# Latent attention and sliding-window attention layers with projections, gates and normalisation

A Trainium2 kernel in raw Bass, and a series of changes to it. Each change is traced through the code, then its result is given.

Every large product splits its operands into a high and a low float32r part, and `product` adds three matmuls into one PSUM bank. In `phase_compress`, SP loads fourteen weight tiles through the slots of `w_raw`; Pool copies each into `w_hi`, and the Vector engine subtracts that copy to make `w_lo`. For each of four chunks of 512 rows, the Tensor engine transposes `x_rows` into two PSUM banks, the Scalar and Vector engines write `x_hi` and `x_lo`, and fourteen output tiles follow. The first five tiles are squared, summed and normalised, the sixth is rotated, and the last eight pass through Silu as gates. Only semaphore counts order the engines and the DMAs: `w_split` frees a weight slot, `x_split` frees a transpose bank, and `consts_in` covers `ident` and `gain`.

## The inputs

The reference program's inputs, by name, type and shape:

~~~text
x: float32 [1, 2048, 1024]
w_in_a: float32 [1, 1024, 1728]
q_norm_a: float32 [1, 384]
kv_norm_a: float32 [1, 256]
w_uq_a: float32 [1, 384, 1536]
w_ukv_a: float32 [1, 256, 2048]
w_o_a: float32 [1, 1024, 1024]
w_kv_shared: float32 [1024, 256]
w_in_b: float32 [1, 1024, 2048]
sinks_b: float32 [1, 16]
w_o_b: float32 [1, 1024, 1024]
rel_bias_table: float32 [32, 16]
ln_gain: float32 [2, 1024]
ln_bias: float32 [2, 1024]
~~~

## The kernel

This version passes the check below. Parts that the changes do not touch are left out, as marked.

~~~python
import math
from contextlib import ExitStack
import numpy as np
import concourse.bass as bass
from concourse import mybir
F32 = mybir.dt.float32
F32R = mybir.dt.float32r
ALU = mybir.AluOpType
ACT = mybir.ActivationFunctionType
AX = mybir.AxisListType
P = 128
D = 1024
S = 2048
KD = D // P
CH = 512
NCH = S // CH
RT = CH // P
EPS = 1e-5
Q_LORA, KV_LORA, ROPE, NOPE, VD, HA = 384, 256, 64, 128, 128, 8
QT, KT = Q_LORA // P, KV_LORA // P
CT = QT + KT
GATE0 = Q_LORA + KV_LORA + ROPE
def r(ap):
    return ap.bitcast(F32)
def wait_apart(eng, sem, count, passed):
    eng.wait_ge(sem, count)
    eng.sem_inc(passed, 1)
def product(nc, out, wh, wl, ah, al, first, last):
    nc.tensor.matmul(out, wh, ah, start=first, stop=False)
    nc.tensor.matmul(out, wh, al, start=False, stop=False)
    return nc.tensor.matmul(out, wl, ah, start=False, stop=last)
def phase_compress(nc, x, w_in, gains, rope_table, ident_in, c_norm, k_rot, gate):
    NT = CT + 1 + D // P
    NG = D // P
    with nc.cleanup_on_exit(), ExitStack() as ctx:
        sb = lambda name, shape, dt=F32: ctx.enter_context(nc.sbuf_tensor(name, shape, dt))
        ps = lambda name: ctx.enter_context(nc.psum_tensor(name, [P, CH], F32))
        sem = lambda name: nc.alloc_semaphore(name)
        w_hi = sb("w_hi", [P, NT, KD, P], F32R)
        w_lo = sb("w_lo", [P, NT, KD, P], F32R)
        w_raw = sb("w_raw", [P, 2, KD, P])
        x_rows = sb("x_rows", [P, RT, D])
        x_hi = sb("x_hi", [P, KD, CH], F32R)
        x_lo = sb("x_lo", [P, KD, CH], F32R)
        c_raw = sb("c_raw", [P, CT, CH])
        sq = sb("sq", [P, CH])
        sq_hi = sb("sq_hi", [P, 2, CH], F32R)
        sq_lo = sb("sq_lo", [P, 2, CH], F32R)
        rms = sb("rms", [P, 2, CH])
        table = sb("table", [P, CH])
        rot = sb("rot", [64, 3, CH])
        gate_out = sb("gate_out", [P, 2, CH])
        gain = sb("gain", [P, CT])
        eps = sb("eps", [P, 1])
        ident = sb("ident", [P, P])
        ones = sb("ones", [P, P], F32R)
        ps_t = [ps(f"ps_t{i}") for i in range(2)]
        ps_c = [ps(f"ps_c{i}") for i in range(2)]
        ps_g = [ps(f"ps_g{i}") for i in range(2)]
        ps_s = [ps(f"ps_s{i}") for i in range(2)]
        consts_in = sem("consts_in")
        w_in_sem = [sem("w_loaded0"), sem("w_loaded1")]
        w_hi_done, w_split = sem("w_hi_done"), sem("w_split")
        consts_set = sem("consts_set")
        x_loaded, table_loaded = sem("x_loaded"), sem("table_loaded")
        xt_done, x_hi_done, x_split = sem("xt_done"), sem("x_hi_done"), sem("x_split")
        tile_done = sem("tile_done")
        sq_done, sq_split, ssq_done = sem("sq_done"), sem("sq_split"), sem("ssq_done")
        c_copied, gate_done, rms_done = sem("c_copied"), sem("gate_done"), sem("rms_done")
        rot_parts, rot_done, rinv_done, c_done = sem("rot_parts"), sem("rot_done"), sem("rinv_done"), sem("c_done")
        c_stored, rot_stored = sem("c_stored"), sem("rot_stored")
        gate_stored = [sem("gate_stored0"), sem("gate_stored1")]
        block = ctx.enter_context(nc.Block())
        @block.sync
        def _(sp):
            sp.dma_start(ident[:, :], ident_in).then_inc(consts_in, 16)
            sp.dma_start(gain[:, :], gains).then_inc(consts_in, 16)
            def load_x(c):
                for t in range(RT):
                    sp.dma_start(x_rows[:, t, :], x[bass.ds(c * CH + t * P, P), :]).then_inc(x_loaded, 16)
                sp.dma_start(table[:, :], rope_table[:, bass.ds(c * CH, CH)]).then_inc(table_loaded, 16)
            load_x(0)
            for n in range(NT):
                if n >= 2:
                    sp.wait_ge(w_split, n - 1)
                dst = w_raw[:, n % 2, :, :]
                if n < CT:
                    pieces = [(0, n * P, P)]
                elif n == CT:
                    c0, h = Q_LORA + KV_LORA, ROPE // 2
                    pieces = [(0, c0, ROPE), (ROPE, c0 + h, h), (ROPE + h, c0, h)]
                else:
                    pieces = [(0, GATE0 + (n - CT - 1) * P, P)]
                for to, at, wide in pieces:
                    sp.dma_start(dst[:, :, to:to + wide],
                                 w_in[:, at:at + wide].rearrange("(k p) n -> p k n", p=P)).then_inc(w_in_sem[n % 2], 16)
            def store(c, more):
                def store_gate(g):
                    sp.wait_ge(gate_done, c * NG + g + 1)
                    sp.dma_start(gate[g, :, bass.ds(c * CH, CH)], gate_out[:, g % 2, :])\
                        .then_inc(gate_stored[g % 2], 16)
                sp.wait_ge(rot_done, c + 1)
                sp.dma_start(k_rot[:, bass.ds(c * CH, CH)], rot[:, 2, :]).then_inc(rot_stored, 16)
                if more:
                    sp.wait_ge(xt_done, c * KD + KD)
                    load_x(c + 1)
                for g in range(3):
                    store_gate(g)
                for t in range(CT):
                    sp.wait_ge(c_done, c * CT + t + 1)
                    sp.dma_start(c_norm[t, :, bass.ds(c * CH, CH)], c_raw[:, t, :]).then_inc(c_stored, 16)
                for g in range(3, NG):
                    store_gate(g)
            with sp.Fori(0, NCH - 1) as c:
                store(c, True)
            store(NCH - 1, False)
            sp.wait_ge(c_stored, 16 * CT * NCH)
            sp.wait_ge(rot_stored, 16 * NCH)
            for q in gate_stored:
                sp.wait_ge(q, 16 * NG // 2 * NCH)
        @block.gpsimd
        def _(pool):
            pool.memset(r(ones[:, :]), 1.0).then_inc(consts_set, 1)
            pool.memset(eps[:, :], EPS).then_inc(consts_set, 1)
            landed = [0, 0]
            for n in range(NT):
                landed[n % 2] += 48 if n == CT else 16
                pool.wait_ge(w_in_sem[n % 2], landed[n % 2])
                pool.tensor_copy(w_hi[:, n, :, :], w_raw[:, n % 2, :, :]).then_inc(w_hi_done, 1)
        @block.tensor
        def _(pe):
            def sum_squares(c, t):
                which, first, last = (0, 0, QT - 1) if t < QT else (1, QT, CT - 1)
                pe.wait_ge(sq_split, c * CT + t + 1)
                if t == 0:
                    pe.wait_ge(rms_done, c * 2)
                nc.tensor.matmul(ps_s[which][:, :], ones[:, :], sq_hi[:, t % 2, :], start=t == first, stop=False)
                nc.tensor.matmul(ps_s[which][:, :], ones[:, :], sq_lo[:, t % 2, :], start=False,
                                 stop=t == last).then_inc(ssq_done, 1)
            pe.wait_ge(consts_in, 32)
            pe.wait_ge(consts_set, 2)
            with pe.Fori(0, NCH) as c:
                pe.wait_ge(x_loaded, c * (16 * RT) + 16 * RT)
                for k in range(KD):
                    if k >= 2:
                        pe.wait_ge(x_split, c * KD + k - 1)
                    for t in range(RT):
                        last = nc.tensor.transpose(ps_t[k % 2][:, t * P:(t + 1) * P],
                                                   x_rows[:, t, k * P:(k + 1) * P], ident[:, :])
                    last.then_inc(xt_done, 1)
                for n in range(NT):
                    bank = ps_c[n % 2] if n <= CT else ps_g[n % 2]
                    if n == 0:
                        pe.wait_ge(c_copied, c * (CT + 1))
                    elif 2 <= n <= CT:
                        pe.wait_ge(c_copied, c * (CT + 1) + n - 1)
                    elif n == CT + 1:
                        pe.wait_ge(gate_done, c * NG)
                    elif n > CT + 2:
                        pe.wait_ge(gate_done, c * NG + n - CT - 2)
                    pe.wait_ge(w_split, n + 1)
                    for k in range(KD):
                        if n == 0:
                            pe.wait_ge(x_split, c * KD + k + 1)
                        last = product(nc, bank[:, :], w_hi[:, n, k, :], w_lo[:, n, k, :], x_hi[:, k, :],
                                       x_lo[:, k, :], k == 0, k == KD - 1)
                    last.then_inc(tile_done, 1)
                    if 2 <= n < CT + 2:
                        sum_squares(c, n - 2)
        @block.scalar
        def _(act):
            act.wait_ge(consts_set, 2)
            with act.Fori(0, NCH) as c:
                act.wait_ge(tile_done, c * NT)
                for k in range(KD):
                    act.wait_ge(xt_done, c * KD + k + 1)
                    nc.scalar.activation(x_hi[:, k, :], ps_t[k % 2][:, :], ACT.Copy).then_inc(x_hi_done, 1)
                for n in range(CT):
                    act.wait_ge(tile_done, c * NT + n + 1)
                    act.wait_ge(sq_split, c * CT + n)
                    if n < 2:
                        act.wait_ge(ssq_done, c * CT)
                    else:
                        act.wait_ge(ssq_done, c * CT + n - 1)
                    nc.scalar.activation(sq[:, :], ps_c[n % 2][:, :], ACT.Square)
                    nc.scalar.activation(sq_hi[:, n % 2, :], ps_c[n % 2][:, :], ACT.Square).then_inc(sq_done, 1)
                for g in range(NG):
                    n = CT + 1 + g
                    act.wait_ge(tile_done, c * NT + n + 1)
                    if g < 2:
                        act.wait_ge(gate_stored[g % 2], c * (8 * NG))
                    else:
                        act.wait_ge(gate_stored[g % 2], c * (8 * NG) + 16 * (g // 2))
                    nc.scalar.activation(gate_out[:, g % 2, :], ps_g[n % 2][:, :], ACT.Silu).then_inc(gate_done, 1)
                    if g == 1:
                        act.wait_ge(ssq_done, c * CT + CT)
                        act.wait_ge(c_done, c * CT)
                        for i, wide in ((0, Q_LORA), (1, KV_LORA)):
                            nc.scalar.activation(rms[:, i, :], ps_s[i][:, :], ACT.Sqrt, bias=eps[:, 0:1],
                                                 scale=1.0 / wide).then_inc(rms_done, 1)
        @block.vector
        def _(dve):
            dve.wait_ge(consts_in, 32)
            def weight_low(n):
                dve.wait_ge(w_hi_done, n + 1)
                nc.vector.tensor_tensor(w_lo[:, n, :, :], w_raw[:, n % 2, :, :], r(w_hi[:, n, :, :]),
                                        ALU.subtract).then_inc(w_split, 1)
            def chunk(c, weights=False):
                for k in range(KD):
                    dve.wait_ge(x_hi_done, c * KD + k + 1)
                    nc.vector.tensor_tensor(x_lo[:, k, :], ps_t[k % 2][:, :], r(x_hi[:, k, :]),
                                            ALU.subtract).then_inc(x_split, 1)
                dve.wait_ge(c_stored, c * (16 * CT))
                for n in range(CT):
                    if weights:
                        weight_low(2 * n + 2)
                        weight_low(2 * n + 3)
                    dve.wait_ge(sq_done, c * CT + n + 1)
                    nc.vector.tensor_tensor(sq_lo[:, n % 2, :], sq[:, :], r(sq_hi[:, n % 2, :]),
                                            ALU.subtract).then_inc(sq_split, 1)
                    nc.vector.tensor_copy(c_raw[:, n, :], ps_c[n % 2][:, :]).then_inc(c_copied, 1)
                if weights:
                    for n in range(2 * CT + 2, NT):
                        weight_low(n)
                dve.wait_ge(tile_done, c * NT + CT + 1)
                dve.wait_ge(table_loaded, c * 16 + 16)
                dve.wait_ge(rot_stored, c * 16)
                bank = ps_c[CT % 2]
                nc.vector.tensor_tensor(rot[:, 0, :], bank[0:64, :], table[0:64, :], ALU.mult).then_inc(rot_parts, 1)
                nc.vector.tensor_tensor(rot[:, 1, :], bank[64:128, :], table[64:128, :], ALU.mult).then_inc(c_copied, 1)
                dve.wait_ge(rot_parts, c + 1)
                dve.wait_ge(c_copied, c * (CT + 1) + CT + 1)
                nc.vector.tensor_tensor(rot[:, 2, :], rot[:, 0, :], rot[:, 1, :], ALU.add).then_inc(rot_done, 1)
                dve.wait_ge(rms_done, c * 2 + 2)
                nc.vector.reciprocal(rms[:, :, :], rms[:, :, :]).then_inc(rinv_done, 1)
                dve.wait_ge(rinv_done, c + 1)
                for n in range(CT):
                    nc.vector.scalar_tensor_tensor(out=c_raw[:, n, :], in0=c_raw[:, n, :], scalar=gain[:, n:n + 1],
                                                   in1=rms[:, int(n >= QT), :], op0=ALU.mult,
                                                   op1=ALU.mult).then_inc(c_done, 1)
            weight_low(0)
            weight_low(1)
            chunk(0, weights=True)
            with dve.Fori(1, NCH) as c:
                chunk(c)
NEG = -1e30
NQC = NCH
NOPE_W, ROPE_W = NOPE, 2 * ROPE
QW = NOPE_W + ROPE_W
SLOTS = 20
KB = 5
TB = 2
LAG = 2
QL = 2
EARLY2 = 3
EARLY = 3
HELD = 3
def mla_plan():
    start = [("k", 0), ("q", 0), ("ql", 0), ("qt", 0), ("qa", 0), ("qb", 0)] + [("s", 0, i, 0) for i in range(RT)]
    start += [("v", 0), ("k", 1), ("v", 1), ("k", 2), ("k", 3)]
    steps = [("vt", 0), ("v", 2), ("vt", 1), ("v", 3), ("q", 1), ("vt", 2), ("ql", 1), ("vt", 3), ("qt", 1), ("qa", 1)]
    held = []
    for g in range(NQC):
        kts = RT * (g + 1)
        pv = [[("t", g, kt)] for kt in range(LAG)]
        pv += [[("t", g, kt + LAG), ("pv", g, kt)] for kt in range(kts - LAG)]
# ... lines 267 to 295 left out
def mla_slots(start, body):
    order = [(0, st) for st in start] + body + [(1 + d, st) for d, st in body]
    number = [st for d, st in body if d == 0 and st[0] in ("t", "vt")]
    last, after = {}, {}
    for d, st in order:
        if st[0] == "s" and st[3] == st[1]:
            for kb in range(st[1] + 1):
                at = slot(st[1], st[2], kb)
                assert last.get(at) != "full"
                after[d, st[1], st[2], kb], last[at] = last.get(at), "full"
        elif st[0] == "t":
            for i in range(RT):
# ... lines 308 to 314 left out
def phase_mla(nc, c_norm, k_rot, gate, w_uq, w_ukv, rope_table, ident_in, gated):
    START, BODY = mla_plan()
    STEPS = START + [st for ahead, st in BODY if not ahead]
    AFTER = mla_slots(START, BODY)
    SCALE = float(NOPE + ROPE) ** -0.5
# ... lines 320 to 325 left out
    UNIT = {u: n for n, u in enumerate(units)}
    HIGHS = [u for u in units if u[0] in ("k", "qn")]
    NU = len(units)
    short = (KB - 1) * (KB - NU % KB if NU % KB else 0)
    BANK = [n % (KB - 1) for n in range(short)] + [n % KB for n in range(NU - short)]
    USE = [BANK[:n].count(BANK[n]) for n in range(NU)]
    USES = [BANK.count(b) for b in range(KB)]
    turns = [st for st in STEPS if st[0] in ("t", "vt")]
    TURN = {t: n for n, t in enumerate(turns)}
    NTU = len(turns)
    PVS = [st for st in STEPS if st[0] == "pv"]
    PV = {t: n for n, t in enumerate(PVS)}
    NPV = len(PVS)
    PT = {("t", p[1], p[2]): n for n, p in enumerate(PVS)}
    AT = [CT * (NCH - 1 - c) for c in range(NCH)]
    BLOCKS = NQC * RT
    def walk(eng, step, split=None):
        for st in START:
            if split and st[0] == "k":
                split(st[1])
            step(0, st)
# ... lines 347 to 352 left out
    with nc.cleanup_on_exit(), ExitStack() as ctx:
        sb = lambda name, shape, dt=F32: ctx.enter_context(nc.sbuf_tensor(name, shape, dt))
        ps = lambda name: ctx.enter_context(nc.psum_tensor(name, [P, CH], F32))
        sem = lambda name: nc.alloc_semaphore(name)
# ... lines 357 to 382 left out
        ps_o = ps("ps_o")
        consts_in = sem("consts_in2")
        c_loaded = [sem(f"c_loaded{i}") for i in range(NCH)]
        kr_loaded, kr_hi_done, kr_split = sem("kr_loaded"), sem("kr_hi_done"), sem("kr_split")
# ... lines 387 to 404 left out
        def block_no(g, i):
            return g * RT + i
        def tiles_before(g, i):
            return RT * g * (g + 1) // 2 + i * (g + 1)
        @block.sync
        def _(sp):
            def load_head(h):
                sp.dma_start(uq_raw[:, :, 0:NOPE + ROPE],
                             w_uq[:, bass.ds(h * (NOPE + ROPE), NOPE + ROPE)].rearrange("(k p) n -> p k n", p=P))\
                    .then_inc(uq_loaded, 16)
                for to, at in ((NOPE + ROPE, NOPE + ROPE // 2), (NOPE + ROPE + ROPE // 2, NOPE)):
                    sp.dma_start(uq_raw[:, :, to:to + ROPE // 2],
                                 w_uq[:, bass.ds(h * (NOPE + ROPE) + at, ROPE // 2)].rearrange("(k p) n -> p k n", p=P))\
                        .then_inc(uq_loaded, 16)
                sp.dma_start(ukv_raw[:, :, :],
# ... lines 420 to 425 left out
            sp.dma_start(go[0:ROPE, :, :], k_rot.rearrange("p (a n) -> p a n", a=4)).then_inc(kr_loaded, 16)
            sp.dma_start(table[:, :], rope_table).then_inc(consts_in, 16)
            sp.dma_start(ident[:, :], ident_in).then_inc(consts_in, 16)
            sp.wait_ge(kr_split, 1)
            def head(h, more):
# ... lines 431 to 454 left out
        def _(pool):
            def split_weights(h):
                pool.wait_ge(uq_loaded, h * 48 + 48)
                wait_apart(pool, ukv_loaded, h * 16 + 16, passed)
                pool.tensor_copy(ukv_hi[:, :, :], ukv_raw[:, :, :]).then_inc(uq_hi_done, 1)
                pool.tensor_copy(uq_hi[:, :, :], uq_raw[:, :, :]).then_inc(uq_hi_done, 1)
                pool.wait_ge(uq_hi_done, h * 2 + 2)
                pool.tensor_tensor(ukv_lo[:, :, :], ukv_raw[:, :, :], r(ukv_hi[:, :, :]), ALU.subtract)
                pool.tensor_tensor(uq_lo[:, :, :], uq_raw[:, :, :], r(uq_hi[:, :, :]), ALU.subtract).then_inc(w_ready, 1)
            def normalise(h, g, i):
                b = block_no(g, i)
                wait_apart(pool, rinv_done, h * BLOCKS + b + 1, passed)
                for kb in range(g + 1):
                    tile = prob[:, slot(g, i, kb), :]
                    pool.tensor_scalar(tile, tile, rinv[:, b % 2:b % 2 + 1], 1.0, ALU.mult, ALU.mult).then_inc(norm_done, 1)
            def step(h, st):
                if st[0] == "s" and st[3] == st[1]:
                    normalise(h, st[1], st[2])
            split_weights(0)
            for st in START:
                step(0, st)
            with pool.Fori(0, HA - 1) as h:
                for ahead, st in BODY:
                    step(h + 1 if ahead else h, st)
                    if st == ("q", NQC - 1):
                        pool.wait_ge(unit_done, h * NU + UNIT["qr", NQC - 1] + 1)
                        split_weights(h + 1)
            for ahead, st in BODY:
                if not ahead:
                    step(HA - 1, st)
        @block.tensor
        def _(pe):
            pe.wait_ge(consts_in, 32)
            def claim(h, unit):
                n = UNIT[unit]
# ... lines 490 to 495 left out
            def step(h, st):
# ... lines 497 to 517 left out
                elif st[0] == "s":
                    _, g, i, kb = st
                    if (g, i, kb) == (0, 0, 0):
                        pe.wait_ge(kr_split, 1)
                    if i == 0 and kb == 0:
                        evacuated(pe, h, ("qn", g))
                        pe.wait_ge(q_rot, h * NQC + g + 1)
                    if i == 0 and kb == g:
                        evacuated(pe, h, ("k", g))
                    out = claim(h, st)
                    wide = CH if kb < g else max(2 * P, (i + 1) * P)
                    keys = slice(kb * CH, kb * CH + wide)
                    rows = slice(i * P, (i + 1) * P)
                    o = out[:, 0:wide]
                    nc.tensor.matmul(o, q_hi[:, rows], k_hi[:, keys], start=True, stop=False)
                    nc.tensor.matmul(o, q_hi[:, rows], k_lo[:, keys], start=False, stop=False)
# ... lines 534 to 565 left out
        def _(act):
# ... lines 567 to 575 left out
            def step(h, st):
                def hi(unit, dst):
                    act.wait_ge(unit_done, h * NU + UNIT[unit] + 1)
                    copy(dst, bank[BANK[UNIT[unit]]][:, :]).then_inc(unit_hi, 1)
                if st[0] == "k":
                    hi(st, k_hi[:, st[1] * CH:(st[1] + 1) * CH])
# ... lines 582 to 594 left out
                elif st[0] == "vt" or st[0] == "t":
                    n = TURN[st]
                    act.wait_ge(turned, h * NTU + n + 1)
                    if st[0] == "vt":
                        dst = v_hi[:, st[1] * RT:(st[1] + 1) * RT, :].rearrange("p a n -> p (a n)")
                        copy(dst, ps_t[n % TB][:, :]).then_inc(turn_hi, 1)
                    else:
                        p = PT[st]
                        j0 = max(0, st[2] - RT * st[1])
                        act.wait_ge(pv_done, h * NPV + (p - LAG if p > LAG else 0))
                        copy(pt_hi[:, p % (LAG + 1), j0 * P:], ps_t[n % TB][:, j0 * P:]).then_inc(turn_hi, 1)
                elif st[0] == "s" and st[3] == st[1]:
                    _, g, i, _ = st
                    b = block_no(g, i)
                    act.wait_ge(neg_done, h * BLOCKS + b + 1)
                    act.wait_ge(rinv_done, h * BLOCKS + (b - 1 if b >= 2 else 0))
                    for kb in range(g + 1):
                        n = UNIT["s", g, i, kb]
                        wide = CH if kb < g else (i + 1) * P
                        back, count = AFTER[g, i, kb]
                        if back == 0:
                            act.wait_ge(turned, h * NTU + count)
                        elif g == 0 and not isinstance(h, int):
                            act.wait_ge(turned, h * NTU - NTU + count)
                        nc.scalar.activation(prob[:, slot(g, i, kb), 0:wide], bank[BANK[n]][:, 0:wide], ACT.Exp,
                                             bias=nmax[:, b % 2:b % 2 + 1], scale=SCALE,
                                             accum_out=sums[:, b % 2, kb:kb + 1]).then_inc(bank_free[BANK[n]], 1)
            walk(act, step, high_part)
        @block.vector
        def _(dve):
            dve.wait_ge(consts_in, 32)
            def low_part(c):
                cols = slice(c * CH, (c + 1) * CH)
# ... lines 628 to 637 left out
            def step(h, st):
                def lo(unit, dst, hi_):
                    n = UNIT[unit]
                    dve.wait_ge(unit_hi, h * len(HIGHS) + HIGHS.index(unit) + 1)
                    nc.vector.tensor_tensor(dst, bank[BANK[n]][:, :], r(hi_), ALU.subtract)\
                        .then_inc(bank_free[BANK[n]], 1)
                def sum_block(h, g, i):
# ... lines 645 to 674 left out
                elif st[0] == "s":
                    _, g, i, kb = st
                    b, n = block_no(g, i), UNIT[st]
                    out = bank[BANK[n]]
                    wide = CH if kb < g else (i + 1) * P
                    dve.wait_ge(unit_done, h * NU + n + 1)
                    if kb == g:
                        nc.vector.memset(out[0:P // 2, wide - P // 2:wide], NEG).then_inc(masked, 1)
                        dve.wait_ge(masked, h * BLOCKS + b + 1)
                    nc.vector.reduce_max(mx[:, b % 2, kb:kb + 1], out[:, 0:wide], AX.X).then_inc(max_done, 1)
                    if kb == g:
                        dve.wait_ge(max_done, h * tiles_before(NQC, 0) + tiles_before(g, i) + g + 1)
# ... lines 687 to 716 left out
DEPTH = 2
ALPHA = (2 * DEPTH) ** 0.25
KVW = 128
WB = 4
HN = D // CH
def phase_out(nc, tag, gated, w_o, res, gain_row, bias_row, ident_in, rows_out, shared=None):
    with nc.cleanup_on_exit(), ExitStack() as ctx:
        sb = lambda name, shape, dt=F32: ctx.enter_context(nc.sbuf_tensor(name + tag, shape, dt))
        ps = lambda name: ctx.enter_context(nc.psum_tensor(name + tag, [P, CH], F32))
        sem = lambda name: nc.alloc_semaphore(name + tag)
# ... lines 727 to 763 left out
        TPR = KD // RT
        BEHIND = {0: (), 1: (), 2: (0, 1), 3: (2,)}
# ... lines 766 to 769 left out
        def _(sp):
            def load_g(c):
                sp.dma_start(g_raw[:, :, :], gated[:, :, bass.ds(c * CH, CH)].rearrange("k p n -> p k n")).then_inc(g_loaded, 16)
            def load_x(c, t):
                sp.dma_start(x_rows[:, t % 2, :], res[bass.ds(c * CH + t * P, P), :]).then_inc(x_loaded[t % 2], 16)
            for k in range(KD):
                if k == 1:
                    load_g(0)
                if k >= WB:
                    sp.wait_ge(w_split, k - WB + 1)
                sp.dma_start(w_raw[:, k % WB, :], w_o[k * P:(k + 1) * P, :]).then_inc(w_loaded[k % WB], 16)
                if k == KD - 1:
                    load_x(0, 0)
                    load_x(0, 1)
                    for dst, src in ((gain, gain_row), (bias, bias_row)):
                        sp.dma_start(dst, src.partition_broadcast(P)).then_inc(consts_in, 16)
                    sp.dma_start(ident[:, :], ident_in).then_inc(consts_in, 16)
            if shared:
                for j in range(2):
# ... lines 789 to 799 left out
            def chunk(c, more):
                for t in range(RT):
                    sp.wait_ge(row_done, c * RT + t + 1)
                    sp.dma_start(rows_out[bass.ds(c * CH + t * P, P), :], y_rows[:, t % 2, :]).then_inc(row_stored[t % 2], 16)
                    if t + 2 < RT:
                        load_x(c, t + 2)
                    elif more:
                        load_x(c + 1, t + 2 - RT)
                    if t == 0 and more:
                        sp.wait_ge(g_split, c * KD + KD)
                        load_g(c + 1)
                    if shared and t == 0 and not is_first(c):
                        store_shared(c - 1)
# ... lines 813 to 824 left out
        def _(pool):
            pool.memset(eps[:, :], EPS).then_inc(eps_set, 1)
            if shared:
                pool.wait_ge(kv_loaded, 32)
                pool.tensor_copy(kv_hi[:, :, :, :], kv_raw[:, :, :, :]).then_inc(kv_hi_done, 1)
                pool.wait_ge(kv_hi_done, 1)
                pool.tensor_tensor(kv_lo[:, :, :, :], kv_raw[:, :, :, :], r(kv_hi[:, :, :, :]), ALU.subtract).then_inc(kv_split, 1)
        @block.tensor
        def _(pe):
            def transpose_rows(c, t):
                if is_first(c) and t == 0:
                    pe.wait_ge(consts_in, 48)
                pe.wait_ge(row_done, c * RT + t + 1)
                for b in range(TPR):
# ... lines 839 to 861 left out
            def chunk(c):
                for t in range(RT):
                    for n in range(HN):
                        u = t * HN + n
                        if u >= 4 or not is_first(c):
                            pe.wait_ge(half_added, c * (RT * HN) + u - 3)
                        for k in range(KD):
                            if u == 0:
                                pe.wait_ge(w_split, k + 1)
                                pe.wait_ge(g_split, c * KD + k + 1)
                            rows, cols = slice(t * P, (t + 1) * P), slice(n * CH, (n + 1) * CH)
                            last = product(nc, ps_y[u % 4][:, :], g_hi[:, k, rows], g_lo[:, k, rows],
                                           wo_hi[:, k, cols], wo_lo[:, k, cols], k == 0, k == KD - 1)
                        last.then_inc(half_done, 1)
                    if shared and t == 0 and not is_first(c):
                        keys_and_values(c - 1)
                    if shared:
                        for before in BEHIND[t]:
                            transpose_rows(c, before)
# ... lines 881 to 886 left out
        def _(act):
            copy = lambda out, in_: nc.scalar.activation(out, in_, ACT.Copy)
            act.wait_ge(eps_set, 1)
            def gated_high(c):
# ... lines 891 to 893 left out
                for k in range(KD):
                    if is_first(c):
                        act.wait_ge(w_loaded[k % WB], 16 * (k // WB + 1))
                        copy(wo_hi[:, k, :], w_raw[:, k % WB, :]).then_inc(w_hi_done, 1)
                    copy(g_hi[:, k, :], g_raw[:, k, :]).then_inc(g_hi_done, 1)
            def turn_high(c, t):
# ... lines 900 to 915 left out
            def chunk(c, more):
                for t in range(RT):
                    if t == RT - 1 and more:
                        gated_high(c + 1)
                    if shared and t == 0 and not is_first(c):
                        turn_high(c - 1, RT - 1)
                    if shared:
                        for before in BEHIND[t]:
                            turn_high(c, before)
                    act.wait_ge(mean_done, c * RT + t + 1)
                    nc.scalar.activation(rstd[:, 0:1], mv[:, 1:2], ACT.Sqrt, bias=eps[:, 0:1], scale=1.0).then_inc(std_done, 1)
                    if shared and t == 0 and not is_first(c):
                        keys_and_values(c - 1)
# ... lines 929 to 937 left out
        def _(dve):
            def gated_low(c):
                if not is_first(c):
                    dve.wait_ge(half_done, c * (RT * HN))
                for k in range(KD):
                    if is_first(c):
                        dve.wait_ge(w_hi_done, k + 1)
                        nc.vector.tensor_tensor(wo_lo[:, k, :], w_raw[:, k % WB, :], r(wo_hi[:, k, :]),
                                                ALU.subtract).then_inc(w_split, 1)
                    dve.wait_ge(g_hi_done, c * KD + k + 1)
                    nc.vector.tensor_tensor(g_lo[:, k, :], g_raw[:, k, :], r(g_hi[:, k, :]), ALU.subtract).then_inc(g_split, 1)
            def turn_low(c, t):
                for b in range(TPR):
                    dve.wait_ge(turn_hi, c * (RT * TPR) + t * TPR + b + 1)
                    at = (slice(None), slice(b * RT, (b + 1) * RT), slice(t * P, (t + 1) * P))
                    nc.vector.tensor_tensor(xt_lo[at], ps_t[b % 2][:, :].rearrange("p (a n) -> p a n", a=RT),
                                            r(xt_hi[at]), ALU.subtract).then_inc(turn_split, 1)
            def keys_and_values(c):
                for h in range(2):
# ... lines 957 to 961 left out
            def chunk(c, more):
                for t in range(RT):
# ... lines 964 to 982 left out
                    if t == 0 and is_first(c):
                        dve.wait_ge(consts_in, 48)
                    for n in range(HN):
                        dve.wait_ge(half_added, row * HN + n + 1)
# ... lines 987 to 1008 left out
def phase_project(nc, xt_hi_in, xt_lo_in, w_in, onehot, rel_table, q_out, gate_out_dram, line):
    NT = 2 * D // P
    with nc.cleanup_on_exit(), ExitStack() as ctx:
        tag = "_b"
        sb = lambda name, shape, dt=F32: ctx.enter_context(nc.sbuf_tensor(name + tag, shape, dt))
        ps = lambda name: ctx.enter_context(nc.psum_tensor(name + tag, [P, CH], F32))
        sem = lambda name: nc.alloc_semaphore(name + tag)
# ... lines 1016 to 1033 left out
        def _(sp):
            def load_x(c, half):
                for piece in range(2):
                    k = piece * KD // 2
                    for dst, src in ((x_hi, xt_hi_in), (x_lo, xt_lo_in)):
                        sp.dma_start(r(dst[:, half, k:k + KD // 2, :]), src[k:k + KD // 2, :, bass.ds(c * CH, CH)]
                                     .rearrange("k p n -> p k n")).then_inc(x_loaded[half][piece], 16)
            def store(c, n):
                sp.wait_ge(tile_read, c * NT + n + 1)
                dst = q_out if n < NT // 2 else gate_out_dram
                sp.dma_start(dst[n % (NT // 2), :, bass.ds(c * CH, CH)], out[:, n % 4, :]).then_inc(stored[n % 4], 16)
            for n in range(NT):
                if n >= 2:
                    sp.wait_ge(w_split, n - 1)
                sp.dma_start(w_raw[:, n % 2, :, :],
                             w_in[:, n * P:(n + 1) * P].rearrange("(k p) n -> p k n", p=P)).then_inc(w_loaded[n % 2], 16)
                if n == 0:
                    sp.dma_start(one_hot[:, :], onehot).then_inc(consts_in, 16)
                    sp.dma_start(rel_tab[:, :], rel_table).then_inc(consts_in, 16)
                    load_x(0, 0)
                if n == NT // 2:
# ... lines 1055 to 1074 left out
        def _(pool):
            for n in range(NT):
                pool.wait_ge(w_loaded[n % 2], 16 * (n // 2 + 1))
                pool.tensor_copy(w_hi[:, n, :, :], w_raw[:, n % 2, :, :]).then_inc(w_hi_done, 1)
        @block.vector
        def _(dve):
            for n in range(NT):
                dve.wait_ge(w_hi_done, n + 1)
                nc.vector.tensor_tensor(w_lo[:, n, :, :], w_raw[:, n % 2, :, :], r(w_hi[:, n, :, :]),
                                        ALU.subtract).then_inc(w_split, 1)
        @block.tensor
        def _(pe):
            pe.wait_ge(consts_in, 32)
            nc.tensor.matmul(ps_line[0:heads, 0:onehot.shape[1]], rel_tab[:, :], one_hot[:, :], start=True,
                             stop=True).then_inc(line_made, 1)
            with pe.Fori(0, NCH // 2) as pair:
                for half in range(2):
                    c = pair * 2 + half
                    for n in range(NT):
                        pe.wait_ge(w_split, n + 1)
                        pe.wait_ge(tile_read, c * NT + (n - 3 if n >= 4 else 0))
                        for k in range(KD):
                            if n == 0 and k % (KD // 2) == 0:
                                pe.wait_ge(x_loaded[half][k // (KD // 2)], pair * 32 + 32)
                            last = product(nc, bank[n % 4][:, :], w_hi[:, n, k, :], w_lo[:, n, k, :], x_hi[:, half, k, :],
                                           x_lo[:, half, k, :], k == 0, k == KD - 1)
                        last.then_inc(tile_done, 1)
        @block.scalar
        def _(act):
            act.wait_ge(line_made, 1)
            nc.scalar.activation(line_sb[:, :], ps_line[0:heads, 0:onehot.shape[1]], ACT.Copy).then_inc(line_copied, 1)
            with act.Fori(0, NCH) as c:
                for n in range(NT):
                    act.wait_ge(tile_done, c * NT + n + 1)
                    act.wait_ge(stored[n % 4], c * (4 * NT) + 16 * (n // 4))
                    if n < NT // 2:
                        nc.scalar.activation(out[:, n % 4, :], bank[n % 4][:, :], ACT.Copy, scale=0.125).then_inc(tile_read, 1)
                    else:
                        nc.scalar.activation(out[:, n % 4, :], bank[n % 4][:, :], ACT.Silu).then_inc(tile_read, 1)
HB, BD = 16, 64
GROUPS = 2
HG = HB // GROUPS
WIN = CH + P
BAND = 2 * P
NEG = -1e30
UNITS = GROUPS * NCH
LW = 3 * P
PAIRS = [(0, 0), (1, 0), (1, 1), (2, 1), (2, 2), (3, 2), (3, 3), (4, 3)]
def phase_swa(nc, q_in, k_in, v_hi_in, v_lo_in, gate_in, sinks, ident_in, line, gated):
    with nc.cleanup_on_exit(), ExitStack() as ctx:
        tag = "_s"
        sb = lambda name, shape, dt=F32: ctx.enter_context(nc.sbuf_tensor(name + tag, shape, dt))
        ps = lambda name: ctx.enter_context(nc.psum_tensor(name + tag, [P, CH], F32))
        sem = lambda name: nc.alloc_semaphore(name + tag)
# ... lines 1129 to 1176 left out
        def left(c, i):
            return P if c == 0 and i == 0 else 0
        @block.sync
        def _(sp):
# ... lines 1181 to 1192 left out
            def store(j, kv):
                sp.dma_start(gated_heads[bass.ds(j + HG * kv, 1)].rearrange("a p n -> p (a n)"), out[:, kv, :]).then_inc(out_stored[kv], 16)
# ... lines 1195 to 1198 left out
            load_bias(0, 0)
            sp.dma_start(ident[:, :], ident_in).then_inc(consts_in, 16)
            for dst, src in ((v_hi, v_hi_in), (v_lo, v_lo_in)):
                sp.dma_start(r(dst[:, :, :]), src.rearrange("p (a n) -> p a n", n=P)).then_inc(v_loaded, 16)
            load_gate(0, 0)
            load_q(0, 1)
# ... lines 1205 to 1225 left out
        def _(pool):
            def q_low(j, m):
                s, kv, c = m % 2, m // NCH, m % NCH
                wait_apart(pool, q_hi_done, done(j, m), passed)
                pool.tensor_tensor(q_lo[:, s, :], q_raw[0:BD, kv, c * CH:(c + 1) * CH], r(q_hh[0:BD, s, :]),
                                        ALU.subtract).then_inc(q_split, 1)
            def normalise(j, m):
                wait_apart(pool, rinv_done, done(j, m), passed)
                for i in range(RT):
                    p = prob[:, m % 4, i, left(m % NCH, i):]
                    pool.tensor_scalar(p, p, rinv[:, m % 4, i:i + 1], 1.0, ALU.mult, ALU.mult).then_inc(norm_done, 1)
            walk(pool, [(0, q_low), (2, normalise)])
        @block.tensor
        def _(pe):
# ... lines 1240 to 1252 left out
            def turn(j, m):
                if m == 0:
                    pe.wait_ge(consts_in, 16)
                for b in range(2):
                    pe.wait_ge(norm_done, done(j, m, RT, 1 if b == 0 else 0))
# ... lines 1258 to 1283 left out
        def _(act):
            copy = lambda out, in_: nc.scalar.activation(out, in_, ACT.Copy)
            def q_high(j, m):
                kv, c = m // NCH, m % NCH
                act.wait_ge(q_loaded[kv], j * 32 + 32)
                freed(act, scored, j, m, 2, RT)
                copy(q_hh[:, m % 2, :], q_raw[:, kv, c * CH:(c + 1) * CH]).then_inc(q_hi_done, 1)
            def softmax(j, m):
                s, kv, c = m % 4, m // NCH, m % NCH
                act.wait_ge(neg_done, done(j, m))
                for i in range(RT):
                    p = prob[:, s, i, left(c, i):]
                    nc.scalar.activation(p, p, ACT.Exp, bias=nmax[:, s, i:i + 1], scale=1.0,
                                         accum_out=sums[:, s, i:i + 1]).then_inc(exp_done, 1)
                nc.scalar.activation(esink[:, s, :], nmax[:, s, :], ACT.Exp, bias=sink[:, kv:kv + 1], scale=1.0).then_inc(sink_done, 1)
            def turn_high(j, m):
                s = m % 2
                for b in range(2):
                    act.wait_ge(turned, done(j, m, 2, 1 - b))
                    freed(act, pv_done, j, m, 2)
                    n = 1 if m % NCH == 0 and b == 0 else 0
                    copy(pt_hi[:, s, 4 * b + n:4 * b + 4, :].rearrange("p a n -> p (a n)"), ps_t[b][:, n * P:]).then_inc(turn_hi, 1)
            walk(act, [(0, q_high), (3, turn_high), (1, softmax)])
        @block.vector
        def _(dve):
# ... lines 1309 to 1335 left out
            def turn_low(j, m):
                s = m % 2
                for b in range(2):
# ... lines 1339 to 1341 left out
                    nc.vector.tensor_tensor(pt_lo[at].rearrange("p a n -> p (a n)"), ps_t[b][:, n * P:],
                                            r(pt_hi[at].rearrange("p a n -> p (a n)")), ALU.subtract).then_inc(turn_split, 1)
            def gating(j, m):
                kv, cols = m // NCH, slice(m % NCH * CH, (m % NCH + 1) * CH)
# ... lines 1346 to 1350 left out
def build(nc, x, w_in_a, gains, w_uq, w_ukv, w_o_a, w_kv, w_in_b, sinks, w_o_b, rel_table, ln_gain, ln_bias,
          rope_table, onehot, ident, out):
    dram = lambda name, shape: nc.dram_tensor(name, shape, F32).ap()
# ... lines 1354 to 1383 left out
def kernel(**inputs):
# ... lines 1385 to 1397 left out
    for name, value in given:
        value = np.ascontiguousarray(value)
        arrays["in_" + name] = value
        args.append(nc.dram_tensor("in_" + name, value.shape, F32, kind="ExternalInput").ap())
    out = nc.dram_tensor("out_rows", [S, D], F32, kind="ExternalOutput").ap()
# ... lines 1403 to 1406 left out
~~~

## The check

Each version is built for the chip and then run in the instruction-level simulator with its race detector on. The run must end, and the outputs must be finite and agree with the reference within bounds. A version can fail by a data race (a PSUM bank conflict among them), a semaphore race, a deadlock, NaN or inf, wrong values, a read of memory that it has not written, or a refusal by the build. The simulator fills memory that was never written with NaN and refuses most reads of bytes that still belong to an earlier tile.

## Change 1, to the kernel above

~~~diff
--- before.py
+++ after.py
@@ -32,13 +32,14 @@
 def phase_compress(nc, x, w_in, gains, rope_table, ident_in, c_norm, k_rot, gate):
     NT = CT + 1 + D // P
     NG = D // P
+    WR = 4
     with nc.cleanup_on_exit(), ExitStack() as ctx:
         sb = lambda name, shape, dt=F32: ctx.enter_context(nc.sbuf_tensor(name, shape, dt))
         ps = lambda name: ctx.enter_context(nc.psum_tensor(name, [P, CH], F32))
         sem = lambda name: nc.alloc_semaphore(name)
         w_hi = sb("w_hi", [P, NT, KD, P], F32R)
         w_lo = sb("w_lo", [P, NT, KD, P], F32R)
-        w_raw = sb("w_raw", [P, 2, KD, P])
+        w_raw = sb("w_raw", [P, WR, KD, P])
         x_rows = sb("x_rows", [P, RT, D])
         x_hi = sb("x_hi", [P, KD, CH], F32R)
         x_lo = sb("x_lo", [P, KD, CH], F32R)
@@ -59,7 +60,7 @@
         ps_g = [ps(f"ps_g{i}") for i in range(2)]
         ps_s = [ps(f"ps_s{i}") for i in range(2)]
         consts_in = sem("consts_in")
-        w_in_sem = [sem("w_loaded0"), sem("w_loaded1")]
+        w_in_sem = [sem(f"w_loaded{i}") for i in range(WR)]
         w_hi_done, w_split = sem("w_hi_done"), sem("w_split")
         consts_set = sem("consts_set")
         x_loaded, table_loaded = sem("x_loaded"), sem("table_loaded")
@@ -74,16 +75,17 @@
         @block.sync
         def _(sp):
             sp.dma_start(ident[:, :], ident_in).then_inc(consts_in, 16)
-            sp.dma_start(gain[:, :], gains).then_inc(consts_in, 16)
             def load_x(c):
                 for t in range(RT):
                     sp.dma_start(x_rows[:, t, :], x[bass.ds(c * CH + t * P, P), :]).then_inc(x_loaded, 16)
+                if isinstance(c, int) and c == 0:
+                    sp.dma_start(gain[:, :], gains).then_inc(consts_in, 16)
                 sp.dma_start(table[:, :], rope_table[:, bass.ds(c * CH, CH)]).then_inc(table_loaded, 16)
             load_x(0)
             for n in range(NT):
-                if n >= 2:
-                    sp.wait_ge(w_split, n - 1)
-                dst = w_raw[:, n % 2, :, :]
+                if n >= WR:
+                    sp.wait_ge(w_split, n - WR + 1)
+                dst = w_raw[:, n % WR, :, :]
                 if n < CT:
                     pieces = [(0, n * P, P)]
                 elif n == CT:
@@ -93,7 +95,7 @@
                     pieces = [(0, GATE0 + (n - CT - 1) * P, P)]
                 for to, at, wide in pieces:
                     sp.dma_start(dst[:, :, to:to + wide],
-                                 w_in[:, at:at + wide].rearrange("(k p) n -> p k n", p=P)).then_inc(w_in_sem[n % 2], 16)
+                                 w_in[:, at:at + wide].rearrange("(k p) n -> p k n", p=P)).then_inc(w_in_sem[n % WR], 16)
             def store(c, more):
                 def store_gate(g):
                     sp.wait_ge(gate_done, c * NG + g + 1)
@@ -122,11 +124,11 @@
         def _(pool):
             pool.memset(r(ones[:, :]), 1.0).then_inc(consts_set, 1)
             pool.memset(eps[:, :], EPS).then_inc(consts_set, 1)
-            landed = [0, 0]
+            landed = [0] * WR
             for n in range(NT):
-                landed[n % 2] += 48 if n == CT else 16
-                pool.wait_ge(w_in_sem[n % 2], landed[n % 2])
-                pool.tensor_copy(w_hi[:, n, :, :], w_raw[:, n % 2, :, :]).then_inc(w_hi_done, 1)
+                landed[n % WR] += 48 if n == CT else 16
+                pool.wait_ge(w_in_sem[n % WR], landed[n % WR])
+                pool.tensor_copy(w_hi[:, n, :, :], w_raw[:, n % WR, :, :]).then_inc(w_hi_done, 1)
         @block.tensor
         def _(pe):
             def sum_squares(c, t):
@@ -203,13 +205,15 @@
             dve.wait_ge(consts_in, 32)
             def weight_low(n):
                 dve.wait_ge(w_hi_done, n + 1)
-                nc.vector.tensor_tensor(w_lo[:, n, :, :], w_raw[:, n % 2, :, :], r(w_hi[:, n, :, :]),
+                nc.vector.tensor_tensor(w_lo[:, n, :, :], w_raw[:, n % WR, :, :], r(w_hi[:, n, :, :]),
                                         ALU.subtract).then_inc(w_split, 1)
             def chunk(c, weights=False):
                 for k in range(KD):
                     dve.wait_ge(x_hi_done, c * KD + k + 1)
                     nc.vector.tensor_tensor(x_lo[:, k, :], ps_t[k % 2][:, :], r(x_hi[:, k, :]),
                                             ALU.subtract).then_inc(x_split, 1)
+                    if weights and k % 4 == 3:
+                        weight_low(k // 4)
                 dve.wait_ge(c_stored, c * (16 * CT))
                 for n in range(CT):
                     if weights:
@@ -238,8 +242,6 @@
                     nc.vector.scalar_tensor_tensor(out=c_raw[:, n, :], in0=c_raw[:, n, :], scalar=gain[:, n:n + 1],
                                                    in1=rms[:, int(n >= QT), :], op0=ALU.mult,
                                                    op1=ALU.mult).then_inc(c_done, 1)
-            weight_low(0)
-            weight_low(1)
             chunk(0, weights=True)
             with dve.Fori(1, NCH) as c:
                 chunk(c)
~~~

The change gives `w_raw` and `w_in_sem` four slots instead of two, issues the `gain` load after the first `x_rows` loads, and moves `weight_low(0)` and `weight_low(1)` into the `x_lo` loop of `chunk`. Two things are to be checked: whether all buffers of `phase_compress` fit in SBUF with the larger `w_raw`, and whether the waits on `w_split`, `w_hi_done` and `x_split` form no cycle.

Per partition `w_hi` and `w_lo` take 57,344 bytes each, `w_raw` now 16,384, `x_rows`, `x_hi` and `x_lo` 16,384 each, `c_raw` 10,240 and the other buffers 27,672: 218,136 in all. The Trainium skill ("SBUF — State Buffer") gives 229,376 active bytes, 16 KiB of them set aside for descriptor rings of GpSimd DMAs. Every printed `dma_start` is on `sp`. The accesses printed in `phase_project` to `w_hi`, `w_lo`, `x_hi`, `x_lo`, `w_raw` and `out` already span 212,992 bytes, before `one_hot` and `rel_tab`, so this build does not withhold those 16 KiB. The buffers fit.

`load_x(0)` and weight loads 0 to 3 meet no wait, and Pool raises `w_hi_done` to 2 from them alone. `weight_low(0)` follows four increments of `x_split` and needs 1; `weight_low(1)` follows eight and needs 2. The first chunk's transposes wait on `x_split` from `k` of 2 and all come before the Tensor engine's first wait on `w_split`. Load n waits for `w_split` n - 3, given by `weight_low(n - 4)`. No cycle exists. `gain` loads once, so `consts_in` totals exactly 32.

Verdict: it passes the check.

Result: the version passed the check.

## Change 2, on top of change 1

~~~diff
--- before.py
+++ after.py
@@ -212,8 +212,6 @@
                     dve.wait_ge(x_hi_done, c * KD + k + 1)
                     nc.vector.tensor_tensor(x_lo[:, k, :], ps_t[k % 2][:, :], r(x_hi[:, k, :]),
                                             ALU.subtract).then_inc(x_split, 1)
-                    if weights and k % 4 == 3:
-                        weight_low(k // 4)
                 dve.wait_ge(c_stored, c * (16 * CT))
                 for n in range(CT):
                     if weights:
@@ -242,6 +240,8 @@
                     nc.vector.scalar_tensor_tensor(out=c_raw[:, n, :], in0=c_raw[:, n, :], scalar=gain[:, n:n + 1],
                                                    in1=rms[:, int(n >= QT), :], op0=ALU.mult,
                                                    op1=ALU.mult).then_inc(c_done, 1)
+            weight_low(0)
+            weight_low(1)
             chunk(0, weights=True)
             with dve.Fori(1, NCH) as c:
                 chunk(c)
~~~

The change takes the calls of `weight_low` out of the `x_lo` loop of `chunk` and issues `weight_low(0)` and `weight_low(1)` before `chunk(0, weights=True)`. Two things are to be checked: whether the first two `w_hi_done` waits can be met before any increment of `x_split`, and whether each weight tile passes through `weight_low` exactly once, in the order that the counts of `w_split` assume.

SP issues `ident`, four `x_rows` loads, `gain`, `table` and weight loads 0 to 3 without a wait, because `if n >= WR:` first holds at 4. Pool runs two memsets, then waits for 16 on `w_in_sem[0]` and 16 on `w_in_sem[1]`, and its two copies bring `w_hi_done` to 2. The Vector engine has passed only `dve.wait_ge(consts_in, 32)`, which the `ident` and `gain` loads fill. None of this chain needs `x_split`, so both early calls can complete with the Tensor engine still at or before its wait at `k` of 2.

The calls are then 0 and 1, `2 * n + 2` and `2 * n + 3` for five values of `n`, giving 2 to 11, and `range(2 * CT + 2, NT)`, giving 12 and 13. The loop over later chunks leaves `weights` False. Fourteen tiles pass once each, in ascending order on one in-order engine, so `w_split` of n + 1 means tile n. Load n waits for n - 3, hence for `weight_low(n - 4)`, the last reader of its slot, which always comes before `weight_low(n)`.

Verdict: it passes the check.

Result: the version passed the check.

## Change 3, to the kernel above

~~~diff
--- before.py
+++ after.py
@@ -210,6 +210,8 @@
                     dve.wait_ge(x_hi_done, c * KD + k + 1)
                     nc.vector.tensor_tensor(x_lo[:, k, :], ps_t[k % 2][:, :], r(x_hi[:, k, :]),
                                             ALU.subtract).then_inc(x_split, 1)
+                    if weights and k % 4 == 3:
+                        weight_low(k // 4)
                 dve.wait_ge(c_stored, c * (16 * CT))
                 for n in range(CT):
                     if weights:
@@ -238,8 +240,6 @@
                     nc.vector.scalar_tensor_tensor(out=c_raw[:, n, :], in0=c_raw[:, n, :], scalar=gain[:, n:n + 1],
                                                    in1=rms[:, int(n >= QT), :], op0=ALU.mult,
                                                    op1=ALU.mult).then_inc(c_done, 1)
-            weight_low(0)
-            weight_low(1)
             chunk(0, weights=True)
             with dve.Fori(1, NCH) as c:
                 chunk(c)
~~~

The change moves `weight_low(0)` and `weight_low(1)` from before `chunk(0, weights=True)` into its `x_lo` loop, after `k` of 3 and 7, with `w_raw` kept at two slots. Two things are to be checked: whether the waits on `x_hi_done`, `x_split`, `w_hi_done` and `w_split` form no cycle, and whether each count of `w_split` still stands for the tile that its waiters expect.

`load_x(0)` and weight loads 0 and 1 are issued before SP's first wait, `sp.wait_ge(w_split, n - 1)` at n of 2. Pool copies those two tiles from the loads alone and brings `w_hi_done` to 2. In the `x_lo` loop, `weight_low(0)` follows four increments of `x_split` and needs `w_hi_done` 1; `weight_low(1)` follows eight and needs 2. Of these four semaphores the first chunk's transposes wait only for `x_split` of `k - 1`, at most 6, and the Tensor engine reaches `w_split` after all eight. SP and Pool stand at load 2 until `weight_low(0)`, and the first chunk's `x_lo` loop does not need that load. No wait closes on itself.

The calls run 0 and 1, then 2 to 11 in pairs over five values of `n`, then 12 and 13, so a `w_split` of n + 1 still means tile n. Load n waits for n - 1, which is `weight_low(n - 2)`, the last reader of slot `n % 2`; that call waited for Pool's copy from the same slot. From n of 2 on, every `weight_low(n)` comes after `weight_low(n - 2)`, so its load is always released first.

Verdict: it passes the check.

Result: the version passed the check.
